# A change to a kernel

A Trainium2 kernel in raw Bass. Each change is traced through the code before it is run; then its result is given, and at the end why.

## The inputs

From the reference program:

~~~python
D_MODEL = 1024
BATCH = 1
SEQ = 512
DEPTH = 1
DEC_BATCH = 8
DEC_SEQ = 4
PAST_LEN = 4096
PAGE_SIZE = 128
HEAD_DIM = 64
NSA_HEADS = 8
NSA_KV_GROUPS = 2
NSA_REP = NSA_HEADS // NSA_KV_GROUPS
NSA_N_BRANCH = 3
CMP_BLOCK = 32
CMP_STRIDE = 16
CMP_SPAN = CMP_BLOCK // CMP_STRIDE
CMP_HIDDEN = 128
SEL_BLOCK = 64
N_SEL = 16
NSA_WINDOW = 512
BLOCKS_PER_PAGE = PAGE_SIZE // SEL_BLOCK
DIL_CONFIGS = ((128, 1), (512, 4), (2048, 16))
N_DIL_GROUPS = 3
DIL_HEADS = 8
SGU_CHUNK = 128
SGU_GROUPS = 8
SGU_WIDTH = SGU_GROUPS * HEAD_DIM
D_FF = 4 * D_MODEL
N_BRANCHES = 3
NSA_Q_W = NSA_HEADS * HEAD_DIM
NSA_KV_W = NSA_KV_GROUPS * HEAD_DIM
DIL_W = DIL_HEADS * HEAD_DIM
COL_SPLITS = (NSA_Q_W, 2 * NSA_N_BRANCH * NSA_KV_W, NSA_N_BRANCH * NSA_HEADS, 3 * N_DIL_GROUPS * DIL_W, 2 * SGU_WIDTH, N_BRANCHES * D_MODEL)
D_IN = sum(COL_SPLITS)
SPLIT_POINTS = tuple(int(c) for c in np.cumsum(COL_SPLITS)[:-1])
BLOCK_Q = 128
SEL_Q_BLOCK = 32
FORCED_SCORE = 1e4
RMS_EPS = 1e-6
~~~

The reference program's inputs, by name, type and shape:

~~~text
x_prompt: float32 [1, 512, 1024]
x_sample: float32 [8, 4, 1024]
cache_cmp_kv: float32 [320, 1, 128, 2, 2, 64]
cache_sel_kv: float32 [320, 1, 128, 2, 2, 64]
cache_win_kv: float32 [8, 1, 512, 2, 2, 64]
cache_dil1_kv: float32 [8, 1, 128, 2, 8, 64]
cache_dil2_kv: float32 [8, 1, 512, 2, 8, 64]
cache_dil3_kv: float32 [8, 1, 2048, 2, 8, 64]
page_table: int32 [8, 32]
norm_mix_g: float32 [1, 1024]
w_in: float32 [1, 1024, 10008]
cmp_pe: float32 [1, 2, 32, 64]
cmp_w1: float32 [1, 2, 2048, 128]
cmp_b1: float32 [1, 2, 128]
cmp_w2: float32 [1, 2, 128, 64]
sgu_ln_g: float32 [1, 512]
sgu_ln_b: float32 [1, 512]
sgu_w: float32 [1, 8, 128, 128]
sgu_b: float32 [1, 8, 128]
w_branch_a: float32 [1, 512, 1024]
w_branch_b: float32 [1, 512, 1024]
w_branch_c: float32 [1, 512, 1024]
w_out: float32 [1, 1024, 1024]
norm_mlp_g: float32 [1, 1024]
w_up: float32 [1, 1024, 4096]
w_down: float32 [1, 4096, 1024]
norm_final_g: float32 [1024]
~~~

## The kernel

This version passes the check below. Parts that the changes do not touch are left out, as marked.

~~~python
from contextlib import ExitStack
import numpy as np
import concourse.bass as bass
from concourse import mybir
F32 = mybir.dt.float32
I32 = mybir.dt.int32
ALU = mybir.AluOpType
ACT = mybir.ActivationFunctionType
AX = mybir.AxisListType
P = 128
D = 1024
KD = D // P
SEQ = 512
B = 8
S = 4
# ... lines 16 to 18 left out
NI = SEQ // P
# ... lines 20 to 24 left out
R = 4
# ... lines 26 to 73 left out
    for at, d in ((C_MC, 1), (C_M4, 4), (C_M16, 16)):
# ... lines 75 to 85 left out
    at = np.arange(P)
# ... lines 87 to 135 left out
    at = 1304 + 4608
# ... lines 137 to 144 left out
    at = 1304 + 4608 + 1024
# ... lines 146 to 197 left out
        at = self.base + self.n
# ... lines 199 to 211 left out
def trunk(nc, t):
    ctx = ExitStack()
    with ctx:
# ... lines 215 to 232 left out
        names = ("const_landed g_landed sq_ready ss_ready std_ready h_ready w_used "
                 "dve_chain act_chain bulk_done out_done store_done".split())
        sm = {n: sem(n) for n in names}
# ... lines 236 to 288 left out
        att = sb("att", [P, 5904], pR)
# ... lines 290 to 305 left out
        gate_t = sb("gate_t", [24, NT], p1)
        uT = att[:, 0:4 * NT].rearrange("p (n q) -> p n q", n=4)
        vn = att[:, 4 * NT:4 * NT + (NI + 1) * 512].rearrange("p (i c) -> p i c", i=NI + 1)
        tmp = att[:, 5 * NT + 2560 - NT:5 * NT + 2560]
        tmp2 = att[:, 5 * NT + 2560:6 * NT + 2560]
        mean = sb("mean", [P, 1], p1)
        var = sb("var", [P, NI + 1], p1)
        ln_gb = sb("ln_gb", [P, 2, 512], p1)
        wsT = sb("wsT", [P, 8, P], p1)
        ws4 = sb("ws4", [NS, 8, NS], p1)
        bs = sb("bs", [P, 4, P + NS], p1)
        rcol = sb("rcol", [P, NI + 1], p1)
        s_t_read = sem("t_read")
        s_t_readS = sem("t_readS")
        s_tr_ready = sem("tr_ready")
        s_tr_read = sem("tr_read")
        s_gexp = sem("gate_tanh")
        s_gate = sem("gate_ready")
        s_uo = sem("u_ready")
        s_vz = sem("v_bank_ready")
        s_vz_read = sem("v_rows_scaled")
        s_gel0 = sem("v_rows_squared")
        s_xg = sem("input_weighted")
        s_rr = sem("deviations_turned")
        s_gel1 = sem("gelu_square")
        s_gel2 = sem("gelu_inner")
        s_gel3 = sem("gelu_tanh")
        s_ln = sem("ln_centred")
        s_lnv = sem("ln_squares_summed")
        s_std = sem("ln_deviation")
        s_v_ready = sem("v_ready")
        s_ws = sem("spatial_weights_ready")
        s_mix = sem("mixed_ready")
        s_rows = sem("gate_rows_landed")
        s_scr = sem("scratch_written")
        s_sgl = sem("sgu_landed")
        s_cw = sem("cmp_weights_landed")
        s_stat = sem("rows_written")
        def squares_pe(pe, k):
            pe.wait_ge(sm["sq_ready"], k + 1)
            for hf in range(2):
                last = pe.matmul(banks[hf][:, 0:HT], ones, sq(k)[:, HT * hf:HT * hf + HT],
                                 start=(k == 0), stop=(k == KD - 1))
            if k == KD - 1:
                last.then_inc(sm["ss_ready"], 1)
        ROWS = (NI,) + tuple(range(NI))
        def rows_of(i):
            return P if i < NI else NS
        def v_bank(i):
            return banks[4 + i] if i < NI else banks[3]
        def v_product(pe, i, k):
            m = rows_of(i)
            return pe.matmul(v_bank(i)[0:m, :], xT[:, k, i * P:i * P + m],
                             ring_slot(wr, U_V + k // 2)[:, (k % 2) * 512:(k % 2) * 512 + 512],
                             start=(k == 0), stop=(k == KD - 1))
        def t_tile(pe, wr, u, n, turn=0, per=0, m=P):
            unit_landed(pe, u, turn, per)
            w = ring_slot(wr, u)
            for k in range(KD):
                pe.matmul(banks[n % 2][0:m, 0:HT], w[:, k * P:k * P + m], hT[:, k, 0:HT],
                          start=(k == 0), stop=(k == KD - 1))
            for k in range(KD):
                last = pe.matmul(banks[2 + n % 2][0:m, 0:HT], w[:, k * P:k * P + m],
                                 hT[:, k, HT:NT], start=(k == 0), stop=(k == KD - 1))
            return last
# ... lines 371 to 377 stand in the diff
        s_xl = [sem("even_keys_landed"), sem("even_values_landed"), sem("odd_pages_landed")]
        s_x = sem("chunk_summed")
        def chunk_home(c):
            return cx_even[c % 2] if c // 2 % 2 == 0 else cx_odd[:, c % 2, :]
        def chunk_landed(eng, c):
            eng.wait_ge(s_xl[c % 2 if c // 2 % 2 == 0 else 2], 256 * (c // 4 + 1))
        def page_of(page, v):
            return t["cmp_pages"][bass.ds(page, 1), v, :, :].rearrange("o p n -> (o p) n")
        def load_even(sp, q, v):
            for i in range(16):
                if i % 8 == 0:
                    pages = page_numbers(mybir.EngineType.SP, q // 2 * PAGES + 16 * (q % 2) + i, 8)
                sp.dma_start(cx_even[v][:, P * i:P * i + P], page_of(pages[i % 8], v)
                             ).then_inc(s_xl[v], 16)
        def load_odd(sp, q):
            for i in range(16):
                if i % 8 == 0:
                    pages = page_numbers(mybir.EngineType.SP, q // 2 * PAGES + 16 * (q % 2) + i, 8)
                sp.dma_start(cx_odd[:, :, P * i:P * i + P],
                             t["cmp_pages"][bass.ds(pages[i % 8], 1), :, :, :].rearrange(
                                 "o v p n -> p (o v) n")).then_inc(s_xl[2], 16)
        with nc.Block() as block:
            @block.sync
            def _(sp):
                sp.dma_start(con[:, 0:C_HEAD], t["con"][:, 0:C_HEAD]).then_inc(sm["const_landed"], 16)
                sp.dma_start(norm_g[:, :, :], t["norm_g"]).then_inc(sm["const_landed"], 16)
                for k in range(KD):
                    sp.dma_start(xT[:, k, :], t["xT"][:, k, :]).then_inc(x_landed[k], 16)
                    if k in (0, 3):
                        load_units(sp, wr, k // 3, 1)
                load_units(sp, wr, 2, RING - 2)
                sp.dma_start(con[:, C_HEAD:C_M4], t["con"][:, C_HEAD:C_M4]).then_inc(s_sgl, 16)
                sp.dma_start(con[:, C_M1:], t["con"][:, C_M1:]).then_inc(s_sgl, 16)
                sp.dma_start(row[:, R_SGU:], t["row"][:, R_SGU:]).then_inc(s_sgl, 16)
                sp.dma_start(ln_gb[:, 0, :], t["ln_g"].to_broadcast([P, 512])
                             ).then_inc(s_sgl, 16)
                sp.dma_start(ln_gb[:, 1, :], t["ln_b"].to_broadcast([P, 512])
                             ).then_inc(s_sgl, 16)
                sp.dma_start(wsT[:, :, :], t["wsT"]).then_inc(s_sgl, 16)
                sp.dma_start(ws4[:, :, :], t["ws4"]).then_inc(s_sgl, 16)
                for hh in range(2):
                    sp.dma_start(bs[hh * DH:hh * DH + DH, :, :],
                                 t["bs"][hh:hh + 1].to_broadcast([DH, 4, P + NS])).then_inc(s_sgl, 16)
                sp.dma_start(pt[:, :], t["page_table"]).then_inc(s_sgl, 16)
                load_units(sp, wr, RING, U_DIL - RING)
                sp.dma_start(w1[:, :, :, :], t["w1"]).then_inc(s_cw, 16)
                sp.dma_start(w2[:, :, :], t["w2"]).then_inc(s_cw, 16)
                sp.dma_start(pe_t[:, :, :], t["pe_t"]).then_inc(s_cw, 16)
                sp.dma_start(b1[:, :], t["b1"]).then_inc(s_cw, 16)
                sp.wait_ge(s_ws, 1)
                sp.wait_ge(sm["w_used"], 16)
                load_even(sp, 0, 0)
                sp.wait_ge(s_t_read, 14)
                sp.wait_ge(s_t_readS, 10)
                sp.dma_start(t["kvT"], kvT[:, :, :]).then_inc(sm["out_done"], 16)
                sp.dma_start(t["kvS"], kvS[:, :, :]).then_inc(sm["out_done"], 16)
                load_even(sp, 0, 1)
                sp.wait_ge(s_v_ready, NI + 1)
                sp.dma_start(t["sgu_v"], vn[0:NS, NI, :]).then_inc(sm["out_done"], 16)
                sp.wait_ge(s_tr_read, 4)
                for g in range(G):
                    sp.dma_start(t["scr_gate"][:, g].rearrange("b s r c -> b s (r c)"),
                                 gate_s[:, 12 * g:12 * g + 12]).then_inc(s_scr, 16)
                sp.dma_start(t["scr_v"], newn[:, 0:2, :]).then_inc(s_scr, 16)
            @block.gpsimd
            def _(pool):
                pool.wait_ge(s_sgl, 16 * 10)
                bulk_copies(pool, 4)
            @block.scalar
            def _(act):
                ch = Chain(act, sm["act_chain"])
                for k in range(KD):
                    act.wait_ge(x_landed[k], 16)
                    act.activation(sq(k), xT[:, k, :], ACT.Square).then_inc(sm["sq_ready"], 1)
                act.wait_ge(sm["const_landed"], 32)
                act.wait_ge(sm["ss_ready"], 1)
                for hf in range(2):
                    last = act.activation(rstd[:, HT * hf:HT * hf + HT], banks[hf][:, 0:HT], ACT.Sqrt,
                                          scale=1.0 / D, bias=con[:, C_EPS:C_EPS + 1])
                last.then_inc(sm["std_ready"], 1)
                def a_half(n):
                    act.wait_ge(sm["w_used"], n + 5)
                    dst = qaT[:, n, :] if n < 4 else kvT[:, n - 8, :]
                    act.activation(dst[:, 0:HT], banks[n % 2][:, 0:HT], ACT.Copy).then_inc(s_t_read, 1)
                for i, at in enumerate(ROWS):
                    m = rows_of(at)
                    act.wait_ge(s_vz_read, i + 1)
                    if i:
                        act.wait_ge(s_lnv, i)
                    act.activation(tmp[0:m, 0:512], vn[0:m, at, :], ACT.Square).then_inc(s_gel0, 1)
                    act.wait_ge(s_gel2, i + 1)
                    act.activation(tmp2[0:m, 0:512], tmp2[0:m, 0:512], ACT.Tanh,
                                   scale=GELU_C).then_inc(s_gel3, 1)
                    act.wait_ge(s_ln, i + 1)
                    act.activation(tmp[0:m, 0:512], vn[0:m, at, :], ACT.Square,
                                   accum_out=var[0:m, at:at + 1]).then_inc(s_lnv, 1)
                    if i >= 2:
                        a_half(i - 2)
                a_half(3)
                for n in range(4):
                    act.wait_ge(sm["w_used"], 9 + n)
                    if n:
                        act.wait_ge(s_uo, n)
                    else:
                        act.wait_ge(s_lnv, NI + 1)
                    bP, bS = banks[n % 2], banks[2 + n % 2]
                    act.activation(uT[:, n, 0:HT], bP[:, 0:HT], ACT.Copy)
                    act.activation(uT[:, n, HT:NT], bS[:, 0:HT], ACT.Copy)
                    act.activation(tmp[:, 0:HT], bP[:, 0:HT], ACT.Square)
                    act.activation(tmp[:, HT:NT], bS[:, 0:HT], ACT.Square).then_inc(s_t_read, 1)
                    act.wait_ge(s_gel2, 6 + n)
                    act.activation(tmp2[:, :], tmp2[:, :], ACT.Tanh, scale=GELU_C).then_inc(s_gel3, 1)
                act.activation(var[:, :], var[:, :], ACT.Sqrt, scale=1.0 / 512,
                               bias=con[:, C_EPS + 1:C_EPS + 2]).then_inc(s_std, 1)
                for n in range(8, 14):
                    a_half(n)
                act.wait_ge(sm["w_used"], 19)
                act.activation(gate_t[:, 0:HT], banks[0][0:24, 0:HT], ACT.Tanh, scale=0.5)
                act.activation(gate_t[:, HT:NT], banks[2][0:24, 0:HT], ACT.Tanh,
                               scale=0.5).then_inc(s_t_read, 1)
            @block.vector
            def _(dve):
                ch = dve_chain.on(dve)
                dve.wait_ge(sm["const_landed"], 32)
                ch.count(dve.memset(var[:, :], 1.0))
                for k in range(KD):
                    dve.wait_ge(sm["sq_ready"], k + 1)
                    dve.tensor_scalar(xT[:, k, :], xT[:, k, :], norm_g[:, 0, k:k + 1], None,
                                      ALU.mult).then_inc(s_xg, 1)
                dve.wait_ge(sm["std_ready"], 1)
                dve.reciprocal(rstd[:, :], rstd[:, :]).then_inc(s_stat, 1)
                dve.wait_ge(s_stat, 1)
# ... lines 510 to 699 left out
        s_sread = sem("scores_read")
# ... lines 701 to 703 left out
        s_tp = sem("group_ready")
# ... lines 705 to 712 left out
        hid = sb("hid", [HID, 2, 2, G, NSEG + 2], p2)
        hsq = att[:, 5376:5376 + G * NSEG].rearrange("p (g s) -> p g s", g=G)
        cx_diff = (sb("cx_diff", [P, UNIT], p2)[:, :],
                   cxp[:, :, :, :].rearrange("p v j n -> p (v j n)")[:, 0:UNIT])
        w_diff = (qkS[:, :, :, :].rearrange("p a b q -> p (a b q)")[:, 0:UNIT], con[:, C_M4:C_M4 + UNIT])
        s_wd = sem("weights_subtracted")
        s_xd = sem("segments_subtracted")
        s_xe = sem("chunk_first_half_read")
        s_xa = sem("chunk_joined")
        s_hs = sem("cmp_hidden_squared")
        s_hi = sem("cmp_hidden_inner")
        s_ht = sem("cmp_hidden_tanh")
        s_ho = sem("cmp_hidden_ready")
        def hidden_pe(pe, kv):
            if kv:
                pe.wait_ge(s_c2, 1)
            for hf in range(2):
                for jj in range(JJ):
                    last = pe.matmul(banks[4 + hf][:, 0:2 * SEGP + 2], w1[:, kv, 8 * hf + jj, :],
                                     cxp[:, kv, jj, :], start=(jj == 0), stop=(jj == JJ - 1))
            last.then_inc(s_hid, 1)
        def second_pe(pe):
            pe.wait_ge(s_c6, 2)
            for g in range(G):
                pe.matmul(banks[4][g * DH:g * DH + DH, 0:NC_P], w2[:, 0, :], hidp[:, 0, g, 0:NC_P],
                          start=True, stop=True)
            for g in range(G):
                last = pe.matmul(banks[5][0:NC_P, g * DH:g * DH + DH], hidp[:, 1, g, 0:NC_P],
                                 w2[:, 1, :], start=True, stop=True)
            last.then_inc(s_ck, 1)
        def bias_dve(dve, ch, kv):
            dve.wait_ge(s_hid, kv + 1)
            x = bias[:, kv:kv + 1]
            ch.link(dve.tensor_tensor(x, banks[4][:, 2 * SEGP:2 * SEGP + 1], b1[:, kv:kv + 1],
                                      ALU.add))
            dve.tensor_tensor(x, x, banks[5][:, 2 * SEGP + 1:2 * SEGP + 2],
                              ALU.add).then_inc(s_bias, 1)
        def hidden_act(act, kv):
            act.wait_ge(s_bias, kv + 1)
            act.activation(hidp[:, kv, :, :],
                           banks[4][:, 0:2 * SEGP].rearrange("p (g s) -> p g s", g=G),
                           ACT.Identity, bias=bias[:, kv:kv + 1]).then_inc(s_c1, 1)
            act.wait_ge(s_c2, kv + 1)
            act.activation(sqp[:, kv, :, 0:NC_P], hidp[:, kv, :, 0:NC_P], ACT.Square).then_inc(s_c3, 1)
        def tanh_act(act, kv):
            act.wait_ge(s_c4, kv + 1)
            x = sqp[:, kv, :, 0:NC_P]
            act.activation(x, x, ACT.Tanh, scale=GELU_C * GELU_A).then_inc(s_c5, 1)
        def join_dve(dve, kv):
            dve.wait_ge(s_c1, kv + 1)
            h = hidp[:, kv, :, 0:NC_P]
            dve.tensor_tensor(h, h, banks[5][:, 0:2 * SEGP].rearrange(
                "p (g s) -> p g s", g=G)[:, :, 1:SEGP], ALU.add).then_inc(s_c2, 1)
        def inner_dve(dve, kv):
            h, q = hidp[:, kv, :, 0:NC_P], sqp[:, kv, :, 0:NC_P]
            dve.wait_ge(s_c3, kv + 1)
            dve.scalar_tensor_tensor(out=q, in0=q, scalar=1.0 / GELU_A, in1=h, op0=ALU.add,
                                     op1=ALU.mult).then_inc(s_c4, 1)
        def outer_dve(dve, kv):
            h, q = hidp[:, kv, :, 0:NC_P], sqp[:, kv, :, 0:NC_P]
            dve.wait_ge(s_c5, kv + 1)
            dve.scalar_tensor_tensor(out=h, in0=q, scalar=1.0, in1=h, op0=ALU.add,
                                     op1=ALU.mult).then_inc(s_c6, 1)
        PAIRS = [(r, i) for i in range(NI - 1, -1, -1) for r in range(R)]
        def pair(n):
            r, i = PAIRS[n]
# ... lines 779 to 788 stand in the diff
            return FIRST_GROUP2[n] + projects(n, False) + {"flip": k, "sum": PAIRS[n][1] + 2}[kind]
        def group2_free_pe(pe, n):
            if n >= 2:
                pe.wait_ge(s_ptc, n - 1)
        def tiles2(n):
            return att[:, 2560 * (n % 2):2560 * (n % 2) + 2560].rearrange("p (h c) -> p h c", h=2)
        flat_b = obT[:, :, :].rearrange("p t q -> p (t q)")
        flipped = [flat_b[:, 0:1024], flat_b[:, 1024:2048]]
        flipped_c = [att[:, 5120:5248], att[:, 5248:5376]]
        class Parts:
            def __init__(self):
                self.n, self.left = 0, 3 * CHUNKS_FIRST
            def step(self):
                self.left = min(6, 3 * CHUNKS - self.n)
            def take(self, n=None):
                n = self.left if n is None else min(n, self.left)
                self.left -= n
                self.n += n
                return range(self.n - n, self.n)
        def diff_pool(pool, c):
            chunk_landed(pool, c)
            if c >= 2:
                pool.wait_ge(s_x, c - 1)
            elif c == 1:
                pool.wait_ge(s_hid, 2)
            x = chunk_home(c).rearrange("p (a e n) -> p a e n", a=16, e=2)
            pool.tensor_tensor(cx_diff[c % 2].rearrange("p (a n) -> p a n", a=16),
                               x[:, :, 0, :], x[:, :, 1, :], ALU.subtract).then_inc(s_xd, 1)
        def weights_pool(pool, kv):
            pool.tensor_tensor(w_diff[kv].rearrange("p (j h) -> p j h", j=JJ),
                               w1[:, kv, 0:JJ, :], w1[:, kv, JJ:2 * JJ, :],
                               ALU.subtract).then_inc(s_wd, 1)
        def parts_pe(pe, parts):
            for n in parts:
                c, part = n // 3, n % 3
                kv = c % 2
                if part == 0:
                    chunk_landed(pe, c)
                    if c >= 2:
                        pe.wait_ge(s_xa, c - 1)
                if part == 2:
                    if c < 2:
                        pe.wait_ge(s_wd, kv + 1)
                    pe.wait_ge(s_xd, c + 1)
                x = chunk_home(c).rearrange("p (a e g j m) -> p a e g j m", a=16, e=2, g=G, j=JJ)
                d = cx_diff[c % 2].rearrange("p (a g j m) -> p a g j m", a=16, g=G, j=JJ)
                for jj in range(JJ):
                    w, rows = ((w1[:, kv, jj, :], x[:, :, 1, :, jj, :]),
                               (w1[:, kv, JJ + jj, :], x[:, :, 0, :, jj, :]),
                               (w_diff[kv][:, P * jj:P * jj + P], d[:, :, :, jj, :]))[part]
                    last = pe.matmul(
                        banks[6 + c % 2][:, P * part:P * part + P].rearrange(
                            "p (g a m) -> p g a m", g=G, m=4),
                        w, rows.rearrange("p a g m -> p g a m"), start=(jj == 0), stop=(jj == JJ - 1))
                if part == 2:
                    last.then_inc(s_x, 1)
        def chunk_blocks(c, shift):
            b, h, kv = c // 4, c // 2 % 2, c % 2
            at = 1 + P * h - shift
            return hid[:, b % 2, kv, :, at:at + P].rearrange("p g (m e) -> p g m e", e=2)
        def chunk_product(c, part):
            return banks[6 + c % 2][:, P * part:P * part + P].rearrange("p (g m) -> p g m", g=G)
        def both(x):
            return x.unsqueeze(3).to_broadcast([P, G, 64, 2])
        def parts_act(act, parts):
            for n in parts:
                c = n // 3
                if n % 3 < 2:
                    continue
# ... lines 858 to 864 stand in the diff
            for n in parts:
                c = n // 3
                if n % 3 < 2:
                    continue
                dve.wait_ge(s_xe, c + 1)
                even = chunk_blocks(c, 0)[:, :, :, 0]
                ch.link(dve.tensor_tensor(even, even, chunk_product(c, 2), ALU.add))
                x = chunk_blocks(c, 1)
                dve.tensor_tensor(x, x, both(chunk_product(c, 1)), ALU.add).then_inc(s_xa, 1)
        def square_act(act, n, kv):
            b = n // 2
            act.wait_ge(s_xa, 4 * b + 4)
            if b or kv:
                act.wait_ge(s_ho, 2 * b + kv)
            act.activation(hsq[:, :, 0:NC_S], hid[:, b % 2, kv, :, 1:1 + NC_S],
                           ACT.Square).then_inc(s_hs, 1)
        def inner_unit_dve(dve, n, kv):
            b = n // 2
            q = hsq[:, :, 0:NC_S]
            dve.wait_ge(s_hs, 2 * b + kv + 1)
            dve.scalar_tensor_tensor(out=q, in0=q, scalar=1.0 / GELU_A,
                                     in1=hid[:, b % 2, kv, :, 1:1 + NC_S],
                                     op0=ALU.add, op1=ALU.mult).then_inc(s_hi, 1)
        def tanh_unit_act(act, n, kv):
            b = n // 2
            act.wait_ge(s_hi, 2 * b + kv + 1)
            act.activation(hsq[:, :, 0:NC_S], hsq[:, :, 0:NC_S], ACT.Tanh,
                           scale=GELU_C * GELU_A).then_inc(s_ht, 1)
        def outer_unit_dve(dve, n, kv):
            b = n // 2
            h = hid[:, b % 2, kv, :, 1:1 + NC_S]
            dve.wait_ge(s_ht, 2 * b + kv + 1)
# ... lines 897 to 903 stand in the diff
            h = hid[:, b % 2]
            for g in range(G):
                pe.matmul(bank[g * DH:g * DH + DH, 0:NC_S], w2[:, 0, :], h[:, 0, g, 1:1 + NC_S],
                          start=True, stop=True)
            for c, m in enumerate((P, NC_S - P)):
                for g in range(G):
                    to = 256 + c * P + g * DH
                    last = pe.matmul(bank[0:m, to:to + DH], h[:, 1, g, 1 + c * P:1 + c * P + m],
# ... lines 912 to 918 stand in the diff
            act.activation(vc[:, b, 0, :], bank[:, 256:256 + P], ACT.Copy, scale=0.5)
            act.activation(vc[0:P - 1, b, 1, :], bank[0:P - 1, 256 + P:512], ACT.Copy,
                           scale=0.5).then_inc(s_ptc, 1)
        def scores2_ab_pe(pe, n):
            r, i, w = pair(n)
            if n:
                pe.wait_ge(s_sread, 2 * n)
            for m, kv in ((0, 2), (2, 4)):
                for hh in range(2):
                    p = slice(hh * DH, hh * DH + DH)
                    last = pe.matmul(banks[m + hh][:, 0:w], qaT[p, r, i * P:i * P + P], kvT[p, kv, 0:w],
                                     start=True, stop=True)
            last.then_inc(s_sc, 1)
        def scores2_c_pe(pe, n):
            r, i, w = pair(n)
            pe.wait_ge(s_sread, 2 * n + 1)
            for hh in range(2):
                p = slice(hh * DH, hh * DH + DH)
                last = pe.matmul(banks[hh][:, 0:NC_P], qaT[p, r, i * P:i * P + P], kcP[p, :],
                                 start=True, stop=True)
            last.then_inc(s_sc, 1)
        def flip2_pe(pe, n, k):
            r, i, w = pair(n)
            at = group2_at(n, "flip", k)
            tiles = range(4 * k, 4 * k + 4)
            pe.wait_ge(s_prob, 2 * n + (1 if tiles[-1] < 2 * i + 2 else 2))
            group2_free_pe(pe, at)
            for m in tiles:
                hh, c = m // (2 * i + 2), m % (2 * i + 2)
                last = pe.transpose(banks[4 + at % 2][:, (m % 4) * P:(m % 4) * P + P],
                                    tiles2(n)[:, hh, c * P:c * P + P], ident)
            last.then_inc(s_tp, 1)
        def flip2_c_pe(pe, n):
            r, i, w = pair(n)
            at = group2_at(n, "flip", i + 1)
            group2_free_pe(pe, at)
            for hh in range(2):
                last = pe.transpose(banks[4 + at % 2][0:NC_P, hh * P:hh * P + P],
                                    tiles2(n)[:, hh, 2 * w:2 * w + NC_P], ident)
            last.then_inc(s_tp, 1)
        def flip2_act(act, n, k):
            r, i, w = pair(n)
            at = group2_at(n, "flip", k)
            act.wait_ge(s_tp, at + 1)
            m, left = 4 * k, 4
            while left:
                hh, c = m // (2 * i + 2), m % (2 * i + 2)
                these = min(left, 2 * i + 2 - c)
                last = act.activation(flipped[hh][:, c * P:c * P + these * P],
                                      banks[4 + at % 2][:, (m % 4) * P:(m % 4) * P + these * P], ACT.Copy)
                m, left = m + these, left - these
            last.then_inc(s_ptc, 1)
        def flip2_c_act(act, n):
            r, i, w = pair(n)
            at = group2_at(n, "flip", i + 1)
            act.wait_ge(s_tp, at + 1)
            for hh in range(2):
                last = act.activation(flipped_c[hh][0:NC_P, :],
                                      banks[4 + at % 2][0:NC_P, hh * P:hh * P + P], ACT.Copy)
            last.then_inc(s_ptc, 1)
        def values2_pe(pe, n):
            r, i, w = pair(n)
            at = group2_at(n, "sum")
            pe.wait_ge(s_ptc, at)
            keys = [(kv, kt) for kv in range(2) for kt in range(i + 1)]
# ... lines 984 to 992 left out
            last.then_inc(s_tp, 1)
        def values2_act(act, n):
            r, i, w = pair(n)
            at = group2_at(n, "sum")
            act.wait_ge(s_tp, at + 1)
            act.activation(oaT[:, r, i * P:i * P + P], banks[4 + at % 2][:, 0:P],
                           ACT.Copy).then_inc(s_ptc, 1)
        def mask2_ab_dve(dve, ch, n):
# ... lines 1001 to 1004 left out
            if n >= 2:
                dve.wait_ge(s_tp, group2_at(n - 2, "sum"))
# ... lines 1007 to 1039 left out
                                          accum_out=att_d[:, n % 2, 3 * hh + k:3 * hh + k + 1])
                last.then_inc(s_exp, 1)
        def norm2_dve(dve, ch, n):
            r, i, w = pair(n)
            T, d = tiles2(n), att_d[:, n % 2, :]
            d3 = d.rearrange("p (h k) -> p h k", h=2)
            dve.wait_ge(s_exp, 2 * n + 2)
            valid = con[:, C_CMV + 32 * i:C_CMV + 32 * i + NC_P]
            ch.count(dve.tensor_tensor(T[:, 0, 2 * w:2 * w + NC_P], T[:, 0, 2 * w:2 * w + NC_P], valid,
                                       ALU.mult))
            ch.link(dve.tensor_tensor(T[:, 1, 2 * w:2 * w + NC_P], T[:, 1, 2 * w:2 * w + NC_P], valid,
                                      ALU.mult))
            ch.link(dve.tensor_reduce(d3[:, :, 0], T[:, :, 2 * w:2 * w + NC_P], AX.X, ALU.add))
            ch.link(dve.tensor_scalar(d3[:, :, 0], d3[:, :, 0], 1e-30, None, ALU.max))
            ch.link(dve.reciprocal(d, d))
            gates = gate_n[:, i, :].rearrange("p (h r k) -> p h r k", h=2, r=R)[:, :, r, :]
            ch.link(dve.tensor_tensor(d3, d3, gates, ALU.mult))
            for hh in range(2):
                if hh:
                    for g in range(2):
                        x = T[:, g, 2 * w:2 * w + NC_P]
                        ch.count(dve.tensor_scalar(x, x, d[:, 3 * g:3 * g + 1], None, ALU.mult))
                for k in range(2):
                    x = T[:, hh, w * k:w * k + w]
                    ins = dve.tensor_scalar(x, x, d[:, 3 * hh + 1 + k:3 * hh + 2 + k], None, ALU.mult)
                    if k == 0:
                        ch.count(ins)
                    else:
                        ins.then_inc(s_prob, 1)
        with nc.Block() as block:
            @block.sync
            def _(sp):
                for q in range(1, CHUNKS // 2):
                    if q % 2:
                        if q >= 3:
                            sp.wait_ge(s_x, 2 * q - 2)
                        load_odd(sp, q)
                    else:
                        for v in range(2):
                            sp.wait_ge(s_x, 2 * q - 3 + v)
                            load_even(sp, q, v)
                sp.wait_ge(s_x, CHUNKS)
                load_units(sp, wr, U_DIL, RING)
            @block.gpsimd
            def _(pool):
                pool.wait_ge(s_cw, 64)
                for kv in range(2):
                    weights_pool(pool, kv)
                    diff_pool(pool, kv)
                for c in range(2, 4):
                    diff_pool(pool, c)
                pool.wait_ge(s_scr, 48)
                pool.dma_start(bgate[:, :, :], t["scr_gate"].rearrange(
                    "(t j) g s r c -> (j g s r) t c", t=2)).then_inc(s_rows, 16)
                for i in range(2):
                    for b in range(B):
                        pool.dma_start(t["new_win"][b, 512 - S:512, P * i:P * i + P],
                                       newn[S * b:S * b + S, 2 + i, :]).then_inc(sm["store_done"], 16)
                for c in range(4, CHUNKS):
                    diff_pool(pool, c)
                pool.wait_ge(s_rows, 16)
                pool.wait_ge(sm["store_done"], 16 * 2 * B)
            @block.scalar
            def _(act):
                fill = Parts()
                for kv in range(2):
# ... lines 1106 to 1112 stand in the diff
                parts_act(act, fill.take(3))
                exp2_act(act, 0)
                parts_act(act, fill.take())
# ... lines 1116 to 1122 stand in the diff
                        project_act(act, n)
                    for k in range(i + 1):
                        flip2_act(act, n, k)
# ... lines 1126 to 1139 stand in the diff
                        project_act(act, n)
            @block.vector
            def _(dve):
                ch = dve_chain.on(dve)
                fill = Parts()
                dve.wait_ge(s_cw, 64)
                ch.count(dve.memset(hid[:, :, :, :, 0:1], 0))
                for kv in range(2):
                    for g in range(G):
                        for j2 in range(2):
                            src = kvT[g * DH:g * DH + DH, kv, :].rearrange(
                                "p (a s j t) -> p t a j s", a=SEQ // P, s=8, t=2)[:, j2]
                            dst = cxp[j2 * DH:j2 * DH + DH, kv, :, SEGP * g:SEGP * g + SEGP]
                            ch.count(dve.tensor_copy(dst.rearrange("p j (a s) -> p a j s", s=8), src))
                    dve.tensor_copy(cxp[:, kv, :, 2 * SEGP:2 * SEGP + 2],
                                    pe_t[:, kv, :].rearrange("p (f j) -> p j f", f=2)).then_inc(s_cx, 1)
                mask2_ab_dve(dve, ch, 0)
                for kv in range(2):
                    bias_dve(dve, ch, kv)
                    join_dve(dve, kv)
                for kv in range(2):
# ... lines 1161 to 1167 stand in the diff
                parts_dve(dve, ch, fill.take())
                for n in range(len(PAIRS)):
                    r, i, w = pair(n)
                    more = n + 1 < len(PAIRS)
# ... lines 1172 to 1188 stand in the diff
                        out, x, y = (("T1", "T3", "B11"), ("T2", "B22", "T1"), ("T3", "B22", "T3"),
                                     ("T4", "B21", "T2"))[n // 2]
                        ch.link(dve.tensor_tensor(HH[out], HH[x], HH[y], ALU.subtract))
                    parts_dve(dve, ch, fill.take())
            @block.tensor
            def _(pe):
                fill = Parts()
                scores2_ab_pe(pe, 0)
                pe.wait_ge(s_cw, 64)
                parts_pe(pe, fill.take(2))
# ... lines 1199 to 1207 stand in the diff
                for n in range(len(PAIRS)):
                    r, i, w = pair(n)
                    more = n + 1 < len(PAIRS)
                    fill.step()
                    if more:
                        scores2_ab_pe(pe, n + 1)
                    parts_pe(pe, fill.take(1 if i == 3 else 2))
                    if projects(n, False):
                        project_pe(pe, n)
                    for k in range(i + 1):
                        flip2_pe(pe, n, k)
                        parts_pe(pe, fill.take(1))
                        if k == 0 and more:
                            scores2_c_pe(pe, n + 1)
                    flip2_c_pe(pe, n)
                    parts_pe(pe, fill.take(1))
                    values2_pe(pe, n)
                    parts_pe(pe, fill.take())
                    if projects(n, True):
                        project_pe(pe, n)
        p2.close()
        p12.close()
        p3 = ExitStack()
        dq2 = sb("dq", [P, 2, 9, NT], p3)
        dv3 = sb("dv", [P, 3, SEQ], p3)
        w1f = w1[:, :, :, :].rearrange("p k j h -> p (k j h)")
        probsT = w1f[:, 0:2560]
        newd = w1f[0:NS, 2560:2560 + 6 * P].rearrange("p (n c) -> p n c", n=6)
        sum1, sum2 = w1f[:, 3328:3840], att[:, 5120:5632]
        px = att[:, 5632:5632 + HT]
        u2, u3 = con[:, C_MC:C_MC + HT], con[:, C_CMP:C_CMP + HT]
        s_hf = sem("product_ready")
        s_px = sem("first_product_kept")
        s_ps = sem("product_summed")
        s_pw = sem("weights_summed")
        s_gt = sem("gate_tanh_ready")
        s_st = [sem("dil_tiles_stored0"), sem("dil_tiles_stored1")]
        s_nd = sem("new_dil_rows_stored")
        s_m4 = sem("dilated_masks_landed")
        s_row = sem("samples_masks_landed")
        s_sr, s_fl, s_fa = s_sread, s_tp, s_ptc
        s_gs = [x_landed[6], x_landed[7]]
        STEPS = 16
        DPAIRS = 20 + (GP - 4) // 2
        DORDER = (1, 2, 6, 7, 4, 5, 3)
        DREAD = {2: 1, 6: 2, 7: 3, 4: 4, 5: 6, 3: 7}
        def step_of(b):
            t, i = b // 4, b % 4
            w, wc = P * (i + 1), P * min(2, i + 1)
            return t, i, w, wc, max(0, i - 1), 2 * (i + 1) + min(2, i + 1)
        def flip_groups(b):
            return -(-2 * step_of(b)[5] // 4)
        FIRST_GROUP = [0]
        for b in range(STEPS):
            FIRST_GROUP += [FIRST_GROUP[-1] + (5 if b % 4 == 0 else 0) + flip_groups(b) + 1]
        def group_at(b, kind, k):
            at = FIRST_GROUP[b]
            if kind == "turn":
                return at + k
            at += 5 if b % 4 == 0 else 0
            return at + (k if kind == "flip" else flip_groups(b))
        def group_bank(n):
            return banks[4 + n % 2]
        def head(b, hh):
            return att[:, 2560 * (b % 2) + 1280 * hh:2560 * (b % 2) + 1280 * hh + 1280]
# ... lines 1273 to 1277 left out
            def take(self, n=None):
                n = self.left if n is None else min(n, self.left)
                self.left -= n
                self.n += n
                return range(self.n - n, self.n)
# ... lines 1283 to 2574 left out
        with nc.Block() as block:
            @block.sync
            def _(sp):
# ... lines 2578 to 2581 left out
                for hf in range(2):
                    for m in range(2 if hf == 0 else 4):
                        n = 4 if hf == 0 else 2
                        sp.wait_ge(sm["h_ready"], 3 * KD + KD * hf + n * m + n)
                        sp.dma_start(t["yT"][:, n * m:n * m + n, HT * hf:HT * hf + HT],
                                     hT[:, n * m:n * m + n, HT * hf:HT * hf + HT]
                                     ).then_inc(sm["out_done"], 16)
# ... lines 2589 to 2795 left out
        with nc.Block() as block:
            @block.sync
            def _(sp):
                sp.wait_ge(sm["out_done"], 48 + 16 * 6)
# ... lines 2800 to 2866 left out
    kv = o["kvT"].transpose(2, 1, 0).reshape(1, 1, SEQ, 3, 2, G, DH)
# ... lines 2868 to 2879 left out
~~~

## The check

Each version is built for the chip and then run in the instruction-level simulator with its race detector on. The run must end, and the outputs must be finite and agree with the reference within bounds. A version can fail by a data race, a semaphore race, a deadlock, NaN or inf, wrong values, a read of memory that it has not written, or a refusal by the build. The simulator fills memory that was never written with NaN and refuses most reads of bytes that still belong to an earlier tile. The race detector takes semaphore waits and drains, with what follows from them, as order. Queue order serves between TensorE's matmuls and transposes, except in the row-tile case below; on another engine it does not order a compute instruction's write after an earlier compute instruction's read, whatever the distance. It also counts as data races, when nothing orders them, two engines on one PSUM bank and 32-partition quadrant, reads included; two matmuls from different row tiles of one tiling mode into one bank and quadrant; and two Pool instructions in which different Q7 cores both read or both write the same 16 partitions, the cores being counted from each operand's start partition. A wait on an engine's compute instruction covers its earlier compute instructions. Most reads of SBUF or PSUM bytes last written under another tensor's name are refused, padding included.

## Change 1, to the kernel above

~~~diff
--- before.py
+++ after.py
@@ -371,7 +371,7 @@
         def mix_bank(n):
             return banks[(1, 4, 5, 0)[n]]
         CHUNKS = 4 * B
-        CHUNKS_FIRST = 4
+        CHUNKS_FIRST = 2
         NBLOCKS = 32
         cx_even = (wr[:, 2:4, :].rearrange("p u n -> p (u n)"), row[:, 0:2 * UNIT])
         cx_odd = wr[:, :, :].rearrange("p (h u) n -> p h (u n)", h=3)[:, 0::2, :]
@@ -779,10 +779,11 @@
             return r, i, P * (i + 1)
         FIRST_GROUP2 = [0]
         for n in range(len(PAIRS)):
-            FIRST_GROUP2 += [FIRST_GROUP2[-1] + PAIRS[n][1] + 3 + (n % 2 == 1)]
+            FIRST_GROUP2 += [FIRST_GROUP2[-1] + PAIRS[n][1] + 3 + (
+                n % 2 == 0 and n > 0 or n == len(PAIRS) - 1)]
         GROUPS2 = FIRST_GROUP2[-1]
         def projects(n, last):
-            return n % 2 == 1 and (n == len(PAIRS) - 1) == last
+            return n == len(PAIRS) - 1 if last else n % 2 == 0 and n > 0
         def group2_at(n, kind, k=0):
             if kind == "project":
                 return FIRST_GROUP2[n + 1] - 1 if projects(n, True) else FIRST_GROUP2[n]
@@ -858,7 +859,7 @@
                 b = c // 4
                 act.wait_ge(s_x, c + 1)
                 if c % 4 == 0 and b >= 2:
-                    act.wait_ge(s_tp, group2_at(2 * b - 3, "project") + 1)
+                    act.wait_ge(s_tp, group2_at(2 * b - 2, "project") + 1)
                 act.activation(chunk_blocks(c, 0), both(chunk_product(c, 0)), ACT.Identity,
                                bias=bias[:, c % 2:c % 2 + 1]).then_inc(s_xe, 1)
         def parts_dve(dve, ch, parts):
@@ -897,7 +898,7 @@
             dve.scalar_tensor_tensor(out=h, in0=hsq[:, :, 0:NC_S], scalar=1.0, in1=h, op0=ALU.add,
                                      op1=ALU.mult).then_inc(s_ho, 1)
         def project_pe(pe, n):
-            b, at = n // 2, group2_at(n, "project")
+            b, at = (n - 1) // 2, group2_at(n, "project")
             bank = banks[4 + at % 2]
             pe.wait_ge(s_ho, 2 * b + 2)
             group2_free_pe(pe, at)
@@ -912,7 +913,7 @@
                                      w2[:, 1, :], start=True, stop=True)
             last.then_inc(s_tp, 1)
         def project_act(act, n):
-            b, at = n // 2, group2_at(n, "project")
+            b, at = (n - 1) // 2, group2_at(n, "project")
             bank = banks[4 + at % 2]
             act.wait_ge(s_tp, at + 1)
             act.activation(kc[:, b, 0:NC_S], bank[:, 0:NC_S], ACT.Copy, scale=0.5)
@@ -1106,7 +1107,7 @@
                     hidden_act(act, kv)
                 for kv in range(2):
                     tanh_act(act, kv)
-                parts_act(act, fill.take(6))
+                parts_act(act, fill.take(3))
                 act.wait_ge(s_ck, 1)
                 act.activation(kcP[:, :], banks[4][:, 0:NC_P], ACT.Copy, scale=0.5)
                 act.activation(vcP[:, :], banks[5][0:NC_P, 0:P], ACT.Copy, scale=0.5).then_inc(s_ckr, 1)
@@ -1116,7 +1117,7 @@
                 for n in range(len(PAIRS)):
                     r, i, w = pair(n)
                     fill.step()
-                    if n % 2 == 0:
+                    if n % 2 == 1:
                         square_act(act, n, 0)
                     parts_act(act, fill.take(1 if i == 3 else 2))
                     if projects(n, False):
@@ -1126,14 +1127,14 @@
                         parts_act(act, fill.take(1))
                     flip2_c_act(act, n)
                     parts_act(act, fill.take(1))
-                    if n % 2 == 0:
+                    if n % 2 == 1:
                         tanh_unit_act(act, n, 0)
                     if n + 1 < len(PAIRS):
                         exp2_act(act, n + 1)
-                    if n % 2 == 0:
+                    if n % 2 == 1:
                         square_act(act, n, 1)
                     values2_act(act, n)
-                    if n % 2 == 0:
+                    if n % 2 == 1:
                         tanh_unit_act(act, n, 1)
                     parts_act(act, fill.take())
                     if projects(n, True):
@@ -1161,7 +1162,7 @@
                     inner_dve(dve, kv)
                 for kv in range(2):
                     outer_dve(dve, kv)
-                parts_dve(dve, ch, fill.take(6))
+                parts_dve(dve, ch, fill.take(3))
                 max2_dve(dve, ch, 0)
                 parts_dve(dve, ch, fill.take(3))
                 norm2_dve(dve, ch, 0)
@@ -1172,17 +1173,17 @@
                     fill.step()
                     if more:
                         mask2_ab_dve(dve, ch, n + 1)
-                    if n % 2 == 0:
+                    if n % 2 == 1:
                         inner_unit_dve(dve, n, 0)
                     parts_dve(dve, ch, fill.take(1 if i == 3 else 2))
                     if more:
                         max2_dve(dve, ch, n + 1)
                     parts_dve(dve, ch, fill.take(i + 2))
-                    if n % 2 == 0:
+                    if n % 2 == 1:
                         outer_unit_dve(dve, n, 0)
                     if more:
                         norm2_dve(dve, ch, n + 1)
-                    if n % 2 == 0:
+                    if n % 2 == 1:
                         inner_unit_dve(dve, n, 1)
                         outer_unit_dve(dve, n, 1)
                     elif n < 8:
@@ -1199,9 +1200,9 @@
                 for kv in range(2):
                     pe.wait_ge(s_cx, kv + 1)
                     hidden_pe(pe, kv)
-                    parts_pe(pe, fill.take(1 + 2 * kv))
+                    parts_pe(pe, fill.take(1))
                 second_pe(pe)
-                parts_pe(pe, fill.take(3))
+                parts_pe(pe, fill.take(1))
                 pe.wait_ge(s_ckr, 1)
                 scores2_c_pe(pe, 0)
                 parts_pe(pe, fill.take())
~~~

### Trace

1. Hunks in diff order.
- `CHUNKS_FIRST` 4 to 2: the opening budget `Parts.left` falls from 12 parts to 6.
- `FIRST_GROUP2`, `projects`: the project group moves from odd pairs to even pairs above 0, plus pair 15 (banks 4/5, `s_tp`, `s_ptc`).
- `parts_act`: the wait before `hid[b % 2]` is reused names pair `2 * b - 2`.
- `project_pe`, `project_act`: `b = (n - 1) // 2`.
- ACT: opening take 6 to 3; square and tanh units move to odd n.
- DVE: opening take 6 to 3; inner and outer units move to odd n, so the `elif n < 8` subtractions run on even n.
- PE: opening takes become 2, 1, 1, 1, rest.

2. Do the part totals agree? `CHUNKS = 32`, so there are 96 parts and 16 pairs. The opening gives 6. Each `step()` gives `min(6, 96 - n)`: steps 0 to 14 give 90, and step 15 gives 0. Step n handles chunks 2n+2 and 2n+3. The takes in the opening sum alike: PE 2+1+1+1+1 = 6, ACT 3+3+0, DVE 3+3+0. Inside a step, the last `take()` on each engine drains the rest. Every part is done once.

3. Can the opening deadlock?
- PE issues parts 0, 1, `hidden_pe(0)`, part 2, `hidden_pe(1)`, part 3, `second_pe`, part 4, then waits `s_ckr`.
- ACT before `s_ckr` takes parts 0 to 2, so it needs `s_x >= 1`, which part 2 gives before `second_pe`. Part 2 needs `s_wd >= 1` and `s_xd >= 1`; Pool gives both before its wait on `s_hid >= 2`.
- ACT's next take needs `s_x >= 2`, from part 5, which PE issues after `s_ckr` and `scores2_c_pe(0)`. ACT has already incremented `s_ckr`. Part 5 needs `s_xd >= 2`, which follows `s_hid >= 2`, raised by `hidden_pe(1)`.
- DVE takes chunk 0 (`s_xe >= 1`) before `max2_dve(0)` and chunk 1 (`s_xe >= 2`) after it; ACT serves chunk 1 before `exp2_act(0)`.
No engine needs something behind its own block.

4. When is a block of hidden rows complete? Block b is chunks 4b to 4b+3. Chunk 4b+3 = 2n+3 gives n = 2b, so block 0 completes in step 0, block 3 in step 6 and block 7 in step 14. `square_act` now runs at n = 2b+1 with `b = n // 2`: n=1 gives 0, n=7 gives 3, n=15 gives 7. Its wait `s_xa >= 4b+4` (4, 16, 32) is met by DVE at the end of step 2b. DVE's units use the same n and b, so `s_hs`, `s_hi`, `s_ht` and `s_ho` run 1 to 16 in the same order on both sides.

5. Does the interleaving within an odd step cycle? ACT reaches `tanh_unit_act(n, 0)` after `inner_unit_dve(n, 0)`, which DVE issues near its start. Before the tanh, ACT has taken (1 or 2)+(i+1)+1 parts; before `outer_unit_dve(n, 0)`, DVE has taken (1 or 2)+(i+2), the same number. `square_act(n, 1)` follows `exp2_act(n + 1)` and needs `s_ho >= 2b+1`, raised before `norm2_dve(n + 1)`. DVE's second inner follows that norm, whose `s_exp` wait ACT has already served. At n=15 the `more` branches vanish, and the unit chain, the flips, the sum and the project remain. No cycle forms.

6. Group numbering. Pair n costs i+3 groups: i+1 flips, one compressed flip, one sum. Pair 0 occupies 0 to 5, pair 1 occupies 6 to 11, and pair 2 has its project at 12 and flips from 13, ending at 18. `FIRST_GROUP2[2] = 12` and `FIRST_GROUP2[3] = 19`, since n=2 adds one. For n=14, `projects(14, True)` is False and `projects(14, False)` True: project first. For n=15, `projects(15, False)` is False and the project sits at `FIRST_GROUP2[16] - 1`, after the sum. Projects number 7+1 = 8 as before, so `GROUPS2` is unchanged and later phases see the same totals. PE and ACT place `project_pe`/`project_act` at matching points, so `s_tp` and `s_ptc` stay monotone with issue order.

7. Which block does each project serve? `(n - 1) // 2`: n=2 gives 0, n=8 gives 3, n=14 gives 6, n=15 gives 7. `s_ho >= 2b+2` is 2, 8, 14, 16. DVE raises 14 at the end of step 13, before PE's project in step 14 needs it; DVE reaches it through `values2_act(13)` and `tanh_unit_act(13, 1)`, neither waiting on step 14. In step 15 the final project needs 16, and DVE's units wait only on ACT work ahead of `project_act`. It closes.

8. Is `hid[b % 2]` overwritten while the project still reads it? Chunk 4b first appears in step 2b-1: chunk 8 in step 3, chunk 28 in step 13. Block b-2 is projected in step 2(b-2)+2 = 2b-2: steps 2 and 12. The new wait, `group2_at(2 * b - 2, "project") + 1`, names exactly that group: for b=2 it is 13. ACT cannot write until PE finished that read, and PE had waited for DVE's `outer_unit_dve`. DVE's `parts_dve` writes follow `s_xe`, hence the same wait. The project was issued a step earlier, so the wait cannot block for ever.

9. Banks 6 and 7: chunk c's part 0 waits `s_xa >= c - 1`, so chunk c-2 has been joined. In step 0, chunk 2 needs `s_xa >= 1` and chunk 3 needs 2; DVE delivers both in its opening. Banks 4 and 5 at groups 0 and 1: `s_ckr` covered the ACT reads of these banks into `kcP` and `vcP`, and `s_c6` covers the DVE reads.

10. Loads. SP's `s_x` thresholds follow PE's order. Chunks 2 and 3 come from `load_odd(sp, 1)` with no wait; chunk 4 waits for `s_x >= 1`. Pool's diff 3 waits for `s_x >= 2`, given by part 5. Pool's later DMAs delay only c >= 4. No cycle.

11. The subtraction list now runs at n = 0, 2, 4, 6, where `n // 2` is still 0 to 3: same order, each one step earlier, `ch.link` between them. Does someone still use the destination then? The definitions of `HH` and its storage are left out. No printed phase-2 line reads a name tied to it, and phase-1 work is behind the block end. This remains the only unseen dependency.

12. Forecast: the riskiest new access is ACT's write of chunk 4b into `hid[b % 2]` in step 2b-1, ordered by `act.wait_ge(s_tp, group2_at(2 * b - 2, "project") + 1)`. Counts, groups and blocks agree for all pairs. A pass is expected, with a small remainder for the unseen `HH` storage.

Verdict before the run: it passes the check (chance of passing: 87 in 100).

### Result

The version failed with a data race.

~~~text
RaceCondition: Single-core race (core 0)
WRITE(att) without proper synchronization with prior op READ(att) that updates out_done to 48, but this WRITE only waited on out_done >= 32. The prior op is SDMA packets on HWDGE queue of SP (qSPDynamicHW) engines 0,1,2,3,4,5,6,7,8,9,10,11,12,13,14,15 (#77 on engine 0).
Prior Instruction I-375 :  SP DMACopy wait:S[v_ready]>=5 out=[dt.float32@out_sgu_v_set:[[512, 32], [1, 512]]] in=[dt.float32@att_set+4224:[[5904, 32], [1, 512]]] queue=qSPDynamicHW mode=Copy oob_is_err=True cce_op=AluOpType.bypass single_packet=False ant_dge_precooked=True  update:S[out_done]+=16
Current Instruction I-4630 : DVE TensorTensor out=[dt.float32@att_set+3840:[[5904, 128], [1, 512]]] in=[dt.float32@bank1_set:[[512, 128], [1, 512]], dt.float32@con_set+258:[[2434, 128], [1, 512]]] op=AluOpType.add  update:S[scores_read]++1
~~~

## Trying a fix

The SP DMA of `vn[0:NS, NI, :]` reads `att` columns 4224 to 4735 and raises `out_done` from 32 to 48. DVE's `mask2_ab_dve(dve, ch, n + 1)` at n=0 writes `tiles2(1)`; its second head starts at 2560+1280 = 3840, the reported address. Previously DVE's opening included chunks 2 and 3. `load_odd(sp, 1)` follows the `sgu_v` DMA in SP's rings, so its landed writes proved that read finished. `CHUNKS_FIRST = 2` leaves chunks 0 and 1; chunk 1's load follows only `kvT` and `kvS`, hence 32. Chunks 2 and 3 now come after the mask write. DVE needs the full count 48 before pair 1's first write; a wait there keeps the shorter opening. No other printed phase-2 write needs this wait: later `tiles2(1)` writes follow it.

~~~diff
--- before.py
+++ after.py
@@ -1173,4 +1173,6 @@
                     fill.step()
                     if more:
+                        if n == 0:
+                            dve.wait_ge(sm["out_done"], 48)
                         mask2_ab_dve(dve, ch, n + 1)
                     if n % 2 == 1:
~~~

All three DMAs behind 48 are issued in the earlier block, so the wait cannot depend on phase 2. The next printed increments of `out_done` are the `yT` stores, ordered after it through later blocks; the final total stays 144. DVE's later writes and ACT's dependent writes to `tiles2(1)` inherit the order. The remaining risk is another order lost with chunks 2 and 3, or the unseen `HH` storage, either hidden by this first race. Chance of passing: 82 in 100.

The patched version passed the check.

The pass confirms that a wait for 48 on DVE, before pair 1's mask, restores the lost order and that the check finds no second fault, also not through `HH`; the patched version was not run on a chip. It cures the fault and keeps the whole change. The count of 48 also includes the `kvT` and `kvS` stores, which DVE was already ordered after (`out_done >= 32` in the message). The wait could equally stand before DVE's `for n in range(len(PAIRS)):`.

## Why change 1 failed

Within one ring a later packet's write comes after an earlier packet's read. That protected the store's source before the change: DVE had followed `s_xe`, `s_x` and `s_xl[2]` back to `load_odd(sp, 1)`, and transfers over 32 and 128 partitions both use 16 engines. The block end did not cover the store.

The Trainium skill's page "DMA: Bandwidth & Descriptors" supports the rule: when a later descriptor of one engine's queue completes, an earlier one has finished reading, though perhaps not writing. After the change DVE waits, before the mask, neither for such a later transfer nor for the store itself, so on a chip too nothing orders this read before the write. No chip run shows whether data would be corrupted.

The trace in hindsight. Step 1 read `CHUNKS_FIRST` only as a part count. Steps 2 and 3 recounted it correctly, but no step listed what the removed chunks 2 and 3 had made DVE wait for before `mask2_ab_dve(dve, ch, n + 1)`.

Step 11 is false where it says "phase-1 work is behind the block end": an issued DMA need not be complete there. Its "only unseen dependency" is false too, and step 12's forecast of a pass left a remainder for `HH` alone; the patched version passed without touching it.

The printed code was enough to suspect the pair, though the definition of `NT` and most of `mask2_ab_dve` are left out. `uT`, `vn` and `tiles2` share `att`. The message is not needed to see that `dma_start(t["sgu_v"], vn[0:NS, NI, :])` has no printed wait on its completion before the last block, or that it stands between `load_even(sp, 0, 1)` and `load_odd(sp, 1)`. Step 10 examined `load_odd(sp, 1)` and the later loads for deadlock only.

To carry over. When a change moves or drops work that waited on a later DMA, list the earlier DMAs on the same rings whose reads this wait also covered, and check each one's source against the next writers of those bytes. A block end need not cover an issued DMA.
